# A change to a kernel

A Trainium2 kernel in Tile for eight cores. Each change is traced through the code before it is run; then its result is given, and at the end why.

## The inputs

From the reference program:

~~~python
D_MODEL = 1024
BATCH = 1
SEQ = 1024
DEPTH = 1
HEAD_DIM = 128
N_Q_HEADS = D_MODEL // HEAD_DIM
N_KV_HEADS = 2
D_ATTN = N_Q_HEADS * HEAD_DIM
D_KV = N_KV_HEADS * HEAD_DIM
WINDOW = 128
BLOCK = 128
ROPE_THETA = 10000.0
D_RNN = (5 * D_MODEL) // 4
RNN_BLOCK_W = 128
N_RNN_BLOCKS = D_RNN // RNN_BLOCK_W
CONV_W = 4
CONV_LEFT = 2
LRU_C = 8.0
N_DIRS = 2
ALPHA = (2.0 * DEPTH) ** 0.25
BETA = (8.0 * DEPTH) ** -0.25
LN_EPS = 1e-5
kernel_name = "hybrid_swa_rglru_deepnorm_encoder"
_drawn_inputs = setup_float32
def setup_float32(seed: int = 0) -> dict:
    key = jax.random.key(0)
    ks = jax.random.split(key, 20)
    total = 2 * D_ATTN + 2 * D_KV + 2 * D_RNN + 2 * D_MODEL
    f32 = jnp.float32
    x = jax.random.normal(ks[0], (BATCH, SEQ, D_MODEL), f32)
    col_scale = jnp.concatenate([
        jnp.ones((D_ATTN + D_KV,), f32),
        jnp.full((D_KV,), BETA, f32),
        jnp.ones((D_ATTN + 2 * D_RNN + 2 * D_MODEL,), f32)])
    w_in = jax.random.normal(ks[1], (DEPTH, D_MODEL, total), f32) * (D_MODEL ** -0.5) * col_scale
    b_in = 0.01 * jax.random.normal(ks[2], (DEPTH, total), f32)
    attn_sink = 0.5 * jax.random.normal(ks[3], (DEPTH, N_Q_HEADS), f32)
    conv_w = 0.5 * jax.random.normal(ks[4], (DEPTH, CONV_W, D_RNN), f32)
    conv_b = 0.01 * jax.random.normal(ks[5], (DEPTH, D_RNN), f32)
    gshape = (DEPTH, N_DIRS, N_RNN_BLOCKS, RNN_BLOCK_W, RNN_BLOCK_W)
    lru_wa = jax.random.normal(ks[6], gshape, f32) * (RNN_BLOCK_W ** -0.5)
    lru_ba = 0.01 * jax.random.normal(ks[7], (DEPTH, N_DIRS, D_RNN), f32)
    lru_wx = jax.random.normal(ks[8], gshape, f32) * (RNN_BLOCK_W ** -0.5)
    lru_bx = 0.01 * jax.random.normal(ks[9], (DEPTH, N_DIRS, D_RNN), f32)
    a_c = jax.random.uniform(ks[10], (DEPTH, N_DIRS, D_RNN), f32, 0.9, 0.999)
    a0 = a_c ** (1.0 / LRU_C)
    lru_lambda = jnp.log(a0) - jnp.log1p(-a0)
    w_branch_attn = jax.random.normal(ks[11], (DEPTH, D_ATTN, D_MODEL), f32) * (D_ATTN ** -0.5) * BETA
    w_branch_rnn = jax.random.normal(ks[12], (DEPTH, D_RNN, D_MODEL), f32) * (D_RNN ** -0.5) * BETA
    w_out = jax.random.normal(ks[13], (DEPTH, D_MODEL, D_MODEL), f32) * (D_MODEL ** -0.5) * BETA
    b_out = 0.01 * jax.random.normal(ks[14], (DEPTH, D_MODEL), f32)
    ln_gain = 1.0 + 0.02 * jax.random.normal(ks[15], (DEPTH, D_MODEL), f32)
    ln_bias = 0.02 * jax.random.normal(ks[16], (DEPTH, D_MODEL), f32)
    return {"x": x, "w_in": w_in, "b_in": b_in, "attn_sink": attn_sink,
            "conv_w": conv_w, "conv_b": conv_b, "lru_wa": lru_wa, "lru_ba": lru_ba,
            "lru_wx": lru_wx, "lru_bx": lru_bx, "lru_lambda": lru_lambda,
            "w_branch_attn": w_branch_attn, "w_branch_rnn": w_branch_rnn,
            "w_out": w_out, "b_out": b_out, "ln_gain": ln_gain, "ln_bias": ln_bias}
def setup_float32(seed=0):
    import zlib
    import numpy as np
    out = dict(_drawn_inputs(seed))
    spreads = {}
    factors = {'b_in': 6.366,
     'attn_sink': 22.57,
     'conv_b': 5.991,
     'lru_ba': 200.0,
     'lru_bx': 64.0,
     'w_branch_attn': 8.0,
     'b_out': 6.85,
     'ln_gain': 23.453,
     'ln_bias': 23.418}
    for name, (base, spread) in spreads.items():
        noise = np.random.default_rng([zlib.crc32(name.encode()), seed]).standard_normal(out[name].shape)
        drawn = base * np.exp(spread * noise) if base else spread * noise
        out[name] = __import__('jax').numpy.asarray(drawn.astype(out[name].dtype))
    for name, factor in factors.items():
        out[name] = (out[name] * factor).astype(out[name].dtype)
    return out
def setup_inputs():
    return {k: jnp.asarray(v).astype(jnp.bfloat16) for k, v in setup_float32(0).items()}
~~~

## The kernel

This version passes the check below. Parts that the changes do not touch are left out, as marked.

~~~python
import numpy as np
import ml_dtypes
import concourse.bass as bass
import concourse.tile as tile
from concourse import mybir
from concourse.libnrt import PhysicalAddress
from concourse.replica_groups import get_dma_mask_from_physical, logical_to_physical_core_id
AF = mybir.ActivationFunctionType
ALU = mybir.AluOpType
BF = mybir.dt.bfloat16
F32 = mybir.dt.float32
ENG = mybir.EngineType
ALPHA = 2.0 ** 0.25
SCALE = 128.0 ** -0.5
EPS = 1e-5
NEG = -1.0e30
NSEL = 216
def input_shard_spec():
    return {
        "attn_sink": (None, "hbm"),
        "conv_w": (None, None, "hbm"),
        "conv_b": (None, "hbm"),
# ... lines 23 to 30 left out
def _tables():
    half = 64
    inv = 10000.0 ** (-np.arange(half, dtype=np.float64) * (2.0 / 128.0))
    rope = np.zeros((4, 128, 2, 512), np.float32)
    mask = np.zeros((4, 128, 2, 384), np.float32)
# ... lines 36 to 39 left out
    small = np.zeros((4, 128, 128), np.float32)
# ... lines 41 to 56 left out
        mA = np.zeros((10, 4), np.float32)
# ... lines 58 to 70 left out
    ident = np.eye(128, dtype=np.float32)
    swap = np.roll(ident, 64, axis=1)
    sel = np.zeros((2, 128, NSEL), np.float32)
    for h in range(2):
# ... lines 75 to 79 left out
        for c, r in enumerate(brow):
            if c == 0:
                sel[h, r, 80:208] = 1.0
            else:
                sel[h, r, 207 + c] = 1.0
    return rope, mask, small, np.stack([ident, swap]), sel
def kernel(tc: tile.TileContext, ins: dict, outs: list) -> None:
    nc = tc.nc
    bf = ml_dtypes.bfloat16
    rope_np, mask_np, small_np, mats_np, sel_np = _tables()
    mask_np = -mask_np
# ... lines 91 to 93 left out
    mats_d = nc.inline_tensor(mats_np.astype(bf), name="matstab")
# ... lines 95 to 103 left out
    PS = bass.MemoryType.PSUM
    with tc.tile_pool(name="sb", bufs=1) as sb, tc.tile_pool(name="ps", bufs=6, space=PS) as ps, tc.tile_pool(name="tp", bufs=2, space=PS) as tpp, tc.tile_pool(name="wt", bufs=6) as wt_:
        ea_cm = tc.tile_pool(name="ea", bufs=1)
        ea = ea_cm.__enter__()
        warm = sb.tile([128, 1], F32, name="warm")
        c16 = sb.tile([128, 2], F32, name="c16")
# ... lines 110 to 112 left out
        junk = sb.tile([128, 512], BF, name="junk")
        nc.vector.memset(junk[:], 0.0)
        mats = sb.tile([128, 2, 128], BF, name="mats")
        nc.scalar.dma_start(out=mats[:], in_=mats_d[:, :, :].rearrange("m p f -> p m f"))
        ident = mats[:, 0, :]
        swap = mats[:, 1, :]
        idf = sb.tile([128, 128], F32, name="idf")
        xin = wt_.tile([128, 4, 1024], BF, name="xin", tag="w")
# ... lines 121 to 123 left out
        hx = ea.tile([3, 1024], BF, name="hx")
# ... lines 125 to 129 left out
        prow = sb.tile([111, 128], BF, name="prow")
        sel = sb.tile([128, NSEL], BF, name="sel")
# ... lines 132 to 136 left out
        def wload(name, col0, width, off, pieces=1):
            t = wt_.tile([128, 8, width], BF, name=name, tag="w")
            st_ = 8 // pieces
            for i in range(pieces):
                nc.sync.dma_start(out=t[:, i * st_:(i + 1) * st_, :], in_=w3[:, i * st_:(i + 1) * st_, bass.ds(off + col0, width)])
            return t
        wxr = wt_.tile([128, 8, 640], BF, name="wxr", tag="w")
# ... lines 144 to 149 left out
        small = sb.tile([128, 128], F32, name="small")
        nc.sync.dma_start(out=small[:], in_=small_d[bass.ds(g, 1), :, :].rearrange("o p f -> p (o f)"))
        wlru = ea.tile([128, 2, 2, 5, 128], BF, name="wlru")
# ... lines 153 to 158 left out
        wkk = sb.tile([128, 8, 128], BF, name="wkk")
        nc.sync.dma_start(out=wkk[:], in_=w3[:, :, bass.ds(h * 128 + 1024, 128)])
        wq = wload("wq", 0, 512, h * 512)
        rope = ea.tile([128, 2, 512], BF, name="rope")
        nc.sync.dma_start(out=rope[:], in_=rope_d[bass.ds(g, 1)].rearrange("o p a f -> p (o a) f"))
        wv = sb.tile([128, 8, 128], BF, name="wv")
        nc.sync.dma_start(out=wv[:], in_=w3[:, :, bass.ds(h * 128 + 1280, 128)])
        wma = wload("wma", 5120, 512, h * 512)
        mask = sb.tile([128, 2, 384], BF, name="mask")
        nc.sync.dma_start(out=mask[:], in_=mask_d[bass.ds(g, 1)].rearrange("o p a f -> p (o a) f"))
        sink = sb.tile([128, 4], F32, name="sink")
        sinkb = sb.tile([128, 4], BF, name="sinkb")
# ... lines 171 to 174 left out
        wba = wt_.tile([128, 4, 1024], BF, name="wba", tag="w")
        wbr = wt_.tile([128, 5, 1024], BF, name="wbr", tag="w")
        nc.sync.dma_start(out=wbr[:], in_=ins["w_branch_rnn"][0].rearrange("(k p) c -> p k c", p=128))
        nc.sync.dma_start(out=wba[:], in_=ins["w_branch_attn"][0].rearrange("(k p) c -> p k c", p=128))
        def late_loads():
            xres = lp.tile([128, 1024], BF, name="xres")
            gb = lp.tile([128, 3, 1024], BF, name="gb")
            nc.sync.dma_start(out=xres[:], in_=xs[bass.ds(pid * 128, 128), :])
            for i, nm_ in ((2, "b_out"), (0, "ln_gain"), (1, "ln_bias")):
                nc.sync.dma_start(out=gb[:, i, :], in_=ins[nm_][:, :].to_broadcast([128, 1024]))
            wo = []
            for c in range(2):
                t = wt_.tile([128, 8, 512], BF, name="wo%d" % c, tag="w")
                nc.sync.dma_start(out=t[:], in_=ins["w_out"][0].rearrange("(k p) c -> p k c", p=128)[:, :, c * 512:(c + 1) * 512])
                wo.append(t)
            return xres, gb, wo
        rc = sb.tile([20, 4, 128], F32, name="rc")
        smg = sb.tile([128, 2, 2, 2, 512], BF, name="smg")
        mrx = sb.tile([128, 1024], BF, name="mrx")
        yb = [sb.tile([128, 8, w_], BF, name="yb%d" % i_) for i_, w_ in enumerate((512, 512))]
        nc.gpsimd.memset(rc[:], 0.0)
        ones = sb.tile([111, 128], BF, name="ones")
        nc.gpsimd.memset(ones[:], 1.0)
        brow = sb.tile([111, 2, 512], BF, name="brow")
        for i in range(2):
            nc.gpsimd.tensor_mul(brow[:, i, :].rearrange("p (c f) -> p c f", c=4), prow[:, :].rearrange("p (o f) -> p o f", o=1).to_broadcast([111, 4, 128]), sel[0:111, 208 + i * 4:212 + i * 4].rearrange("p (c o) -> p c o", o=1).to_broadcast([111, 4, 128]))
        def psum():
            return ps.tile([128, 512], F32, name="acc", tag="acc")
        with tc.collective(replica_groups=[list(range(8))], shared_outs=[rc[:], smg[:], mrx[:], yb[0][:], yb[1][:]], sems=9) as cc:
            s_c, s_m, s_x, *s_y = cc.sems
            def send(arm, to, dst, src, sem):
                base = arm.logical - arm.logical % 8
                phys = logical_to_physical_core_id(base + to, arm.node_id_4)
                pa = PhysicalAddress.from_phys(phys, node_id=arm.node_id_4)
                m = get_dma_mask_from_physical(arm.pa.phys, phys)
                cc.remote_dma(dst, src, remote_sem=sem, pid=pa.pnc, routing_id=pa.rid, dma_engine_mask=m)
                return bin(m).count("1")
            ms = tc.manual_schedule(engines={ENG.PE, ENG.Activation, ENG.DVE, ENG.Pool})
            ms.__enter__()
            def spin(n):
                wp = tpp.tile([128, 512], F32, name="wp", tag="pt")
                for i in range(n):
                    nc.tensor.matmul(wp[:], lhsT=junk[:, 0:128], rhs=junk[:], start=True, stop=True)
            spin(7)
            xT = sb.tile([128, 8, 512], BF, name="xT")
            def xtrans(b):
                pt = tpp.tile([128, 8, 128], BF, name="pt", tag="pt")
                for k in range(8):
                    nc.tensor.transpose(pt[:, k, :], xin[:, b, k * 128:(k + 1) * 128], ident)
                lo_, hi_ = {0: (0, 126), 1: (128, 256), 2: (256, 384), 3: (385, 512)}[b]
                nc.vector.tensor_copy(xT[:, :, lo_:hi_], pt[:, :, lo_ - b * 128:hi_ - b * 128])
# ... lines 226 to 228 left out
            ph = ps.tile([128, 8, 4], BF, name="ph", tag="acc")
# ... lines 230 to 234 left out
            def xr_mm(k, n):
                nc.tensor.matmul(acc[n][:, 0:259], lhsT=wxr[:, k, n * 128:(n + 1) * 128], rhs=xT[:, k, 126:385], start=(k == 0), stop=(k == 7))
# ... lines 237 to 239 left out
            pp = tpp.tile([128, 80], F32, name="pp", tag="pt")
            nc.tensor.matmul(pp[:], lhsT=prow[:, :], rhs=sel[0:111, 0:80], start=True, stop=True)
            par = sb.tile([128, 80], F32, name="par")
            nc.vector.tensor_copy(par[:], pp[:])
            lam = par[:, 64:74]
            n4 = sb.tile([128, 10], F32, name="n4")
            lt = sb.tile([128, 10], F32, name="lt")
            lr = sb.tile([128, 10], F32, name="lr")
# ... lines 248 to 251 left out
            diag = ea.tile([128, 20, 128], BF, name="diag", tag="dq")
            for n in range(5):
                for jj in range(4):
                    c = jj * 5 + n
                    if n < 3:
                        nc.vector.tensor_scalar(diag[:, c, :], ident, par[:, 24 + c:25 + c], None, op0=ALU.mult)
                    else:
                        nc.scalar.activation(diag[:, c, :], ident, AF.Copy, scale=par[:, 24 + c:25 + c])
            phalf = sb.tile([128, 80], F32, name="phalf")
            bqs = sb.tile([128, 4], F32, name="bqs")
            nc.gpsimd.tensor_scalar(phalf[:], par[:], 0.5, None, op0=ALU.mult)
            nc.gpsimd.tensor_scalar(bqs[:], par[:, 0:4], -SCALE, None, op0=ALU.mult)
            nc.gpsimd.tensor_scalar(lr[:], lam, -1.0, 0.0, op0=ALU.mult, op1=ALU.max)
# ... lines 265 to 270 left out
            xr = ea.tile([128, 5, 260], BF, name="xr")
            for n in range(5):
# ... lines 273 to 275 left out
                nc.gpsimd.tensor_scalar(xr[:, n, 0:2], xr[:, n, 0:2], small[:, 0:1], None, op0=ALU.mult)
                nc.gpsimd.tensor_scalar(xr[:, n, 258:259], xr[:, n, 258:259], small[:, 1:2], None, op0=ALU.mult)
            xc = ea.tile([128, 5, 256], BF, name="xc")
            for n in range(5):
                pc = psum()
                for jj in range(4):
                    nc.tensor.matmul(pc[:, 0:256], lhsT=diag[:, jj * 5 + n, :], rhs=xr[:, n, jj:jj + 256], start=(jj == 0), stop=(jj == 3))
                nc.scalar.activation(xc[:, n, :], pc[:, 0:256], AF.Identity, bias=par[:, 19 + n:20 + n])
            a = sb.tile([128, 10, 256], F32, name="a")
            hs = sb.tile([128, 10, 256], BF, name="hs")
            tsum = sb.tile([128, 10], F32, name="tsum")
            wu = sb.tile([128, 10, 256], BF, name="wu")
            a2 = ea.tile([128, 10, 256], F32, name="a2")
            sq_ = ea.tile([128, 20, 128], BF, name="sq", tag="dq")
            sq = sq_[:].rearrange("p (n a) f -> p n (a f)", a=2)
            cs = sb.tile([128, 20], F32, name="cs")
            zero = sb.tile([128, 1], BF, name="zero")
            nc.gpsimd.memset(zero[:], 0.0)
            gts = {}
            def gate(d, n):
                u = d * 5 + n
                pg = psum()
                nc.tensor.matmul(pg[:, 0:256], lhsT=wlru[:, 0, d, n, :], rhs=xc[:, n, :], start=True, stop=True)
                nc.tensor.matmul(pg[:, 256:512], lhsT=wlru[:, 1, d, n, :], rhs=xc[:, n, :], start=True, stop=True)
                tr = ea.tile([128, 256], F32, name="tr", tag="tr", bufs=3)
                nc.scalar.activation(tr[:], pg[:, 0:256], AF.Tanh, scale=0.5, bias=phalf[:, 44 + u:45 + u], accum_out=tsum[:, u:u + 1])
                ti = ea.tile([128, 256], F32, name="ti", tag="ti", bufs=3)
                nc.scalar.activation(ti[:], pg[:, 256:512], AF.Tanh, scale=0.5, bias=phalf[:, 54 + u:55 + u])
                nc.gpsimd.tensor_scalar(a[:, u, :], tr[:], 1.0, n4[:, u:u + 1], op0=ALU.add, op1=ALU.mult)
                gts[u] = ti
            def gate_u(d, n):
                u = d * 5 + n
                nc.vector.scalar_tensor_tensor(wu[:, u, :], gts[u][:], 1.0, xc[:, n, :], op0=ALU.add, op1=ALU.mult)
            def scan(u, init):
                sl = slice(None) if u < 5 else slice(None, None, -1)
                nc.vector.tensor_tensor_scan(hs[:, u, sl], a[:, u, sl], wu[:, u, sl], init, op0=ALU.mult, op1=ALU.add)
            kT = sb.tile([128, 512], BF, name="kT")
            qT = sb.tile([128, 4, 256], BF, name="qT")
            kb_ = ea.tile([128, 512], BF, name="kb")
            qb_ = ea.tile([128, 4, 256], BF, name="qb")
            v = sb.tile([128, 4, 128], BF, name="v")
            hold = {}
            def k_proj():
                pk = psum()
                for k in range(8):
                    nc.tensor.matmul(pk[:], lhsT=wkk[:, k, :], rhs=xT[:, k, :], start=(k == 0), stop=(k == 7))
                hold["k"] = pk
            def k_evac():
                nc.vector.tensor_scalar(kb_[:], hold["k"][:], par[:, 4:5], None, op0=ALU.add)
            def k_swap():
                pk2 = psum()
                nc.tensor.matmul(pk2[:], lhsT=swap, rhs=kb_[:], start=True, stop=True)
                hold["k2"] = pk2
            def k_rope():
                pk2 = hold["k2"]
                t1 = ea.tile([128, 512], BF, name="rt1", tag="rt1", bufs=2)
                t2 = ea.tile([128, 512], BF, name="rt2", tag="rt2", bufs=2)
                nc.vector.tensor_mul(t1[:], kb_[:], rope[:, 0, :])
                nc.vector.tensor_mul(t2[:], pk2[:], rope[:, 1, :])
                nc.vector.tensor_add(kT[:], t1[:], t2[:])
            def v_proj():
                pv = psum()
                for b in range(4):
                    for k in range(8):
                        nc.tensor.matmul(pv[:, b * 128:(b + 1) * 128], lhsT=xT[:, k, b * 128:(b + 1) * 128], rhs=wv[:, k, :], start=(k == 0), stop=False)
                    nc.tensor.matmul(pv[:, b * 128:(b + 1) * 128], lhsT=sel[0:111, 80:208], rhs=prow[:, :], start=False, stop=True)
                hold["v"] = pv
            def v_evac():
                nc.scalar.copy(v[:].rearrange("p b f -> p (b f)"), hold["v"][:])
            def q_proj(hp):
                pq = psum()
                for i in range(2):
                    hd = hp * 2 + i
                    for k in range(8):
                        nc.tensor.matmul(pq[:, i * 256:(i + 1) * 256], lhsT=wq[:, k, hd * 128:(hd + 1) * 128], rhs=xT[:, k, 128:384], start=(k == 0), stop=(k == 7))
                hold["q%d" % hp] = pq
            def q_evac(hp):
                pq = hold["q%d" % hp]
                for i in range(2):
                    hd = hp * 2 + i
                    nc.vector.tensor_scalar(qb_[:, hd, :], pq[:, i * 256:(i + 1) * 256], -SCALE, bqs[:, hd:hd + 1], op0=ALU.mult, op1=ALU.add)
            def q_swap(hp):
                pq2 = psum()
                nc.tensor.matmul(pq2[:], lhsT=swap, rhs=qb_[:, hp * 2:hp * 2 + 2, :], start=True, stop=True)
                hold["p%d" % hp] = pq2
            def q_rope(hp):
                pq2 = hold["p%d" % hp]
                t1 = ea.tile([128, 512], BF, name="rt1", tag="rt1", bufs=2)
                t2 = ea.tile([128, 512], BF, name="rt2", tag="rt2", bufs=2)
                cosb = rope[:, 0:1, 128:384].to_broadcast([128, 2, 256])
                sinb = rope[:, 1:2, 128:384].to_broadcast([128, 2, 256])
                (nc.gpsimd if hp else nc.vector).tensor_mul(t1[:].rearrange("p (a f) -> p a f", a=2), qb_[:, hp * 2:hp * 2 + 2, :], cosb)
                nc.vector.tensor_mul(t2[:].rearrange("p (a f) -> p a f", a=2), pq2[:].rearrange("p (a f) -> p a f", a=2), sinb)
                nc.vector.tensor_add(qT[:, hp * 2:hp * 2 + 2, :].rearrange("p a f -> p (a f)"), t1[:], t2[:])
            d0 = slice(0, 5)
            d1 = slice(5, 10)
            for n in range(5):
                gate(0, n)
            xtrans(0)
            xtrans(3)
            k_proj()
            for n in range(4):
                gate_u(0, n)
            gate(1, 0)
            gate(1, 1)
            k_evac()
            gate_u(0, 4)
# ... lines 383 to 410 left out
            q_rope(1)
            nc.scalar.activation(sq[:, d1, :], a2[:, d1, :], AF.Sqrt, bias=c16[:, 0:1])
            v_evac()
            def scans_a():
                nc.vector.tensor_mul(wu[:, d0, :], sq[:, d0, :], wu[:, d0, :])
                nc.gpsimd.tensor_mul(wu[:, d1, :], sq[:, d1, :], wu[:, d1, :])
                for u in range(10):
                    scan(u, 0.0)
                nc.vector.tensor_copy(cs[:, 10:15], hs[:, 0:5, 255])
                nc.vector.tensor_copy(cs[:, 15:20], hs[:, 5:10, 0])
            csT = sb.tile([20, 128], F32, name="csT")
            def carry_send():
                pcs = tpp.tile([20, 128], F32, name="pcs", tag="pt")
                nc.tensor.transpose(pcs[:], cs[:], idf[:])
                nc.vector.tensor_copy(csT[:], pcs[:])
            def carry_post():
                for arm in tc.SwitchCoreId([ENG.Pool], n=128):
                    r = arm.logical % 8
                    for t in range(4):
                        to = 2 * t + r % 2
                        if to != r:
                            send(arm, to, rc[:, r // 2, :], csT[:], s_c)
            sgr = sb.tile([128, 5, 256], BF, name="sgr")
            sga = sb.tile([128, 4, 256], BF, name="sga")
            def silu_mm(*units):
                pg = psum()
                for half, (wt, n, bcol, dst) in enumerate(units):
                    for k in range(8):
                        nc.tensor.matmul(pg[:, half * 256:half * 256 + 256], lhsT=wt[:, k, n * 128:(n + 1) * 128], rhs=xT[:, k, 128:384], start=(k == 0), stop=(k == 7))
                for half, (wt, n, bcol, dst) in enumerate(units):
                    nc.scalar.activation(dst[:, n, :], pg[:, half * 256:half * 256 + 256], AF.Silu, bias=par[:, bcol:bcol + 1])
            ur = [(wgr, n, 14 + n, sgr) for n in range(5)]
            ua = [(wga, n, 5 + n, sga) for n in range(4)]
            smine = sb.tile([128, 2, 2, 512], BF, name="smine")
            def sig(b, i):
                wt = (wma, wmr)[i]
                pm = psum()
                for k in range(8):
                    nc.tensor.matmul(pm[:], lhsT=xT[:, k, (1 + b) * 128:(2 + b) * 128], rhs=wt[:, k, :], start=(k == 0), stop=False)
                nc.tensor.matmul(pm[:], lhsT=ones[:], rhs=brow[:, i, :], start=False, stop=True)
                tm = sb.tile([128, 512], BF, name="tm", tag="tm", bufs=2)
                nc.scalar.activation(tm[:], pm[:], AF.Tanh, scale=0.5)
                nc.gpsimd.tensor_scalar(smine[:, b, i, :], tm[:], 0.5, 0.5, op0=ALU.mult, op1=ALU.add)
            ag = sb.tile([128, 4, 256], BF, name="ag")
            atn = {}
            def scores_init(b):
                nm = sb.tile([128, 4], F32, name="nm", tag="nm", bufs=2)
                rs = sb.tile([128, 4], F32, name="rs", tag="rs", bufs=2)
                es = sb.tile([128, 4], F32, name="es", tag="es", bufs=2)
                p = sb.tile([128, 4, 384], BF, name="p", tag="p", bufs=2)
                atn[b] = (p, rs, es, nm)
            def scores_mm(b):
                hold["s%d" % b] = []
                for hd in range(4):
                    s_ = psum()
                    nc.tensor.matmul(s_[:, 0:384], lhsT=qT[:, hd, b * 128:(b + 1) * 128], rhs=kT[:, b * 128:b * 128 + 384], start=True, stop=True)
                    hold["s%d" % b].append(s_)
            def softmax(b):
                p, rs, es, nm = atn[b]
                for hd in range(4):
                    s_ = hold["s%d" % b][hd]
                    sm = sb.tile([128, 384], F32, name="sm", tag="sm", bufs=3)
                    nc.vector.tensor_tensor_reduce(out=sm[:], in0=s_[:, 0:384], in1=mask[:, b, :], scale=1.0, scalar=sink[:, hd:hd + 1], op0=ALU.add, op1=ALU.min, accum_out=nm[:, hd:hd + 1])
                    nc.scalar.activation(p[:, hd, :], sm[:], AF.Exp, scale=-1.0, bias=nm[:, hd:hd + 1], accum_out=rs[:, hd:hd + 1])
                nc.vector.tensor_sub(es[:], nm[:], sink[:])
                nc.scalar.activation(es[:], es[:], AF.Exp)
            def norm(b):
                p, rs, es, nm = atn[b]
                nc.vector.tensor_add(rs[:], rs[:], es[:])
                nc.vector.reciprocal(rs[:], rs[:])
                dg = lp.tile([128, 4, 128], BF, name="dg", tag="dg", bufs=2)
                for hd in range(4):
                    nc.vector.tensor_scalar(dg[:, hd, :], ident, rs[:, hd:hd + 1], None, op0=ALU.mult)
                atn[b] = (p, dg)
            def attend(b):
                p, dg = atn[b]
                po = psum()
                pTs = []
                for kb in range(3):
                    pt = tpp.tile([128, 4, 128], F32, name="ptp", tag="pt")
                    for hd in range(4):
                        nc.tensor.matmul(pt[:, hd, :], lhsT=p[:, hd, kb * 128:(kb + 1) * 128], rhs=dg[:, hd, :], start=True, stop=True)
                    pT = lp.tile([128, 512], BF, name="pT", tag="pT", bufs=3)
                    nc.scalar.copy(pT[:], pt[:].rearrange("p a f -> p (a f)"))
                    pTs.append(pT)
                hold["po%d" % b] = (po, pTs)
            def attend2(b):
                po, pTs = hold["po%d" % b]
                for kb in range(3):
                    nc.tensor.matmul(po[:], lhsT=v[:, b + kb, :], rhs=pTs[kb][:], start=(kb == 0), stop=(kb == 2))
            def attend3(b):
                po, pTs = hold["po%d" % b]
                nc.vector.tensor_mul(ag[:, :, b * 128:(b + 1) * 128], po[:].rearrange("p (a f) -> p a f", a=4), sga[:, :, b * 128:(b + 1) * 128])
            def carry_wait():
                for arm in tc.SwitchCoreId([ENG.Pool], n=128):
                    r = arm.logical % 8
                    tot = 0
                    for t in range(4):
                        to = 2 * t + r % 2
                        if to != r:
                            phys = logical_to_physical_core_id(arm.logical - r + to, arm.node_id_4)
                            tot += bin(get_dma_mask_from_physical(phys, arm.pa.phys)).count("1")
                    cc.wait_inc(s_c, tot, acquire=[rc[:]])
            def carries():
                af = lp.tile([128, 10, 4], F32, name="af")
                ef = lp.tile([128, 10, 4], F32, name="ef")
                prc = tpp.tile([128, 4, 20], F32, name="prc", tag="pt")
                for t in range(4):
                    nc.tensor.transpose(prc[:, t, :], rc[:, t, :], idf[0:20, 0:20])
                nc.vector.tensor_mul(af[:], prc[:, :, 0:10].rearrange("p s k -> p k s"), small[:, 8:48].rearrange("p (k s) -> p k s", s=4))
                nc.vector.tensor_add(af[:], af[:], small[:, 48:88].rearrange("p (k s) -> p k s", s=4))
                nc.vector.tensor_mul(ef[:], prc[:, :, 10:20].rearrange("p s k -> p k s"), small[:, 88:128].rearrange("p (k s) -> p k s", s=4))
                caf = ca[:].rearrange("p k s -> p (k s)")
                aff = af[:].rearrange("p k s -> p (k s)")
                eff = ef[:].rearrange("p k s -> p (k s)")
                nc.vector.tensor_tensor_scan(caf[:, 0:20], aff[:, 0:20], eff[:, 0:20], 0.0, op0=ALU.mult, op1=ALU.add)
                nc.vector.tensor_tensor_scan(caf[:, 20:40][:, ::-1], aff[:, 20:40][:, ::-1], eff[:, 20:40][:, ::-1], 0.0, op0=ALU.mult, op1=ALU.add)
            def correct(n):
                scan(n, ca[:, n, 3:4])
                scan(5 + n, ca[:, 5 + n, 0:1])
                hb = lp.tile([128, 256], BF, name="hb", tag="hb", bufs=2)
                nc.vector.tensor_add(hb[:], hs[:, n, :], hs[:, 5 + n, :])
                nc.vector.tensor_mul(rT[:, n, :], hb[:], sgr[:, n, :])
            def smg_send(b):
                for arm in tc.SwitchCoreId([ENG.Pool], n=128):
                    r = arm.logical % 8
                    for to in (r, r ^ 1):
                        lb = 0 if b != to % 2 else 1
                        send(arm, to, smg[:, r % 2, lb].rearrange("p b c -> p (b c)"), smine[:, b].rearrange("p b c -> p (b c)"), s_m)
            def smg_wait():
                for arm in tc.SwitchCoreId([ENG.Pool], n=128):
                    r = arm.logical % 8
                    tot = 0
                    for to in (r, r ^ 1):
                        phys = logical_to_physical_core_id(arm.logical - r + to, arm.node_id_4)
                        tot += 2 * bin(get_dma_mask_from_physical(phys, arm.pa.phys)).count("1")
                    cc.wait_inc(s_m, tot, acquire=[smg[:]])
            nc.gpsimd.tensor_scalar(sink[:], sinkb[:], -1.0, None, op0=ALU.mult)
            sig(0, 0)
            scores_init(0)
            scores_mm(0)
            softmax(0)
            scans_a()
            sig(0, 1)
            sig(1, 0)
            scores_init(1)
            scores_mm(1)
            sig(1, 1)
            silu_mm(ur[0], ur[1])
            carry_send()
            carry_post()
            smg_send(0)
            smg_send(1)
            ea_cm.__exit__(None, None, None)
            lp_cm = tc.tile_pool(name="lp", bufs=1)
            lp = lp_cm.__enter__()
            ca = lp.tile([128, 10, 4], F32, name="ca")
            rT = lp.tile([128, 5, 256], BF, name="rT")
            xres, gb, wo = late_loads()
            norm(0)
            softmax(1)
            attend(0)
            silu_mm(ur[2], ur[3])
            norm(1)
            silu_mm(ur[4], ua[0])
            attend2(0)
            carry_wait()
            carries()
            attend(1)
            silu_mm(ua[1], ua[2])
            silu_mm(ua[3])
            attend2(1)
            for n in range(5):
                correct(n)
            attend3(0)
            attend3(1)
            smg_wait()
            xb = lp.tile([128, 1024], F32, name="xb")
            nc.gpsimd.tensor_scalar(xb[:], xres[:], ALPHA, None, op0=ALU.mult)
            nc.gpsimd.tensor_add(xb[:], xb[:], gb[:, 2, :])
            nc.scalar.activation(warm[:], c16[:, 0:1], AF.Sqrt)
            mp = lp.tile([128, 2, 1024], BF, name="mp")
            mAs = {}
            def off(lb):
                return first if lb == 0 else (first * (-1) + 128)
            def branch_r(lb, c):
                pR = psum()
                for k in range(5):
                    nc.tensor.matmul(pR[:], lhsT=rT[:, k, bass.ds(off(lb), 128)], rhs=wbr[:, k, c * 512:(c + 1) * 512], start=(k == 0), stop=(k == 4))
                mA = lp.tile([128, 512], BF, name="mA", tag="mA", bufs=4)
                nc.vector.tensor_mul(mA[:], pR[:], smg[:, c, lb, 1, :])
                mAs[lb, c] = mA
            def branch_a_mm(lb, c):
                pA = psum()
                for k in range(4):
                    nc.tensor.matmul(pA[:], lhsT=ag[:, k, bass.ds(off(lb), 128)], rhs=wba[:, k, c * 512:(c + 1) * 512], start=(k == 0), stop=(k == 3))
                return pA
            def branch_a(lb, c):
                pA = branch_a_mm(lb, c)
                mR = lp.tile([128, 512], BF, name="mR", tag="mR", bufs=2)
                nc.vector.tensor_mul(mR[:], pA[:], smg[:, c, lb, 0, :])
                nc.vector.tensor_add(mp[:, lb, c * 512:(c + 1) * 512], mAs[lb, c][:], mR[:])
            branch_r(0, 0)
            branch_r(0, 1)
            branch_a(0, 0)
            branch_a(0, 1)
            for arm in tc.SwitchCoreId([ENG.Pool], n=128):
                r = arm.logical % 8
                tot = send(arm, r ^ 1, mrx[:], mp[:, 0, :], s_x)
                cc.wait_inc(s_x, tot, acquire=[mrx[:]])
            branch_r(1, 0)
            branch_r(1, 1)
            pA = [branch_a_mm(1, c) for c in range(2)]
            for c in range(2):
                nc.vector.tensor_add(mAs[1, c][:], mAs[1, c][:], mrx[:, c * 512:(c + 1) * 512])
            spin(4)
            mT = lp.tile([128, 8, 128], BF, name="mT")
            pt = tpp.tile([128, 8, 128], BF, name="pt", tag="pt")
            for c in range(2):
                mR = lp.tile([128, 512], BF, name="mR", tag="mR", bufs=2)
                nc.vector.tensor_mul(mR[:], pA[c][:], smg[:, c, 1, 0, :])
                nc.vector.tensor_add(mp[:, 1, c * 512:(c + 1) * 512], mAs[1, c][:], mR[:])
                for k in range(4 * c, 4 * c + 4):
                    nc.tensor.transpose(pt[:, k, :], mp[:, 1, k * 128:(k + 1) * 128], ident)
            spin(4)
            nc.scalar.copy(mT[:, 0:4, :], pt[:, 0:4, :])
            nc.scalar.copy(mT[:, 4:8, :], pt[:, 4:8, :])
            z = lp.tile([128, 1024], F32, name="z")
            bn = lp.tile([128, 4, 6], F32, name="bn")
            for c in range(4):
                pz = psum()
                for k in range(8):
                    nc.tensor.matmul(pz[:, 0:256], lhsT=mT[:, k, :], rhs=wo[c // 2][:, k, (c % 2) * 256:(c % 2) * 256 + 256], start=(k == 0), stop=(k == 7))
                nc.vector.tensor_add(z[:, c * 256:(c + 1) * 256], xb[:, c * 256:(c + 1) * 256], pz[:, 0:256])
                nc.vector.bn_stats(bn[:, c, :], z[:, c * 256:(c + 1) * 256])
            mv = lp.tile([128, 2], F32, name="mv")
            nc.vector.bn_aggr(mv[:], bn[:])
            rstd = lp.tile([128, 2], F32, name="rstd")
            nc.scalar.activation(rstd[:, 0:1], mv[:, 1:2], AF.Sqrt, bias=c16[:, 1:2])
            nc.vector.reciprocal(rstd[:, 1:2], rstd[:, 0:1])
            nmr = lp.tile([128, 1], F32, name="nmr")
            nc.vector.tensor_scalar(nmr[:], mv[:, 0:1], rstd[:, 1:2], -1.0, op0=ALU.mult, op1=ALU.mult)
            cut = [slice(0, 512), slice(512, 1024)]
            zn = [lp.tile([128, 512], BF, name="zn%d" % c) for c in range(2)]
            y = [lp.tile([128, 512], BF, name="y%d" % c) for c in range(2)]
            nc.scalar.activation(zn[1][:], z[:, cut[1]], AF.Identity, scale=rstd[:, 1:2], bias=nmr[:])
            nc.vector.tensor_scalar(zn[0][:], z[:, cut[0]], mv[:, 0:1], rstd[:, 1:2], op0=ALU.subtract, op1=ALU.mult)
            for c in range(2):
                nc.vector.tensor_mul(zn[c][:], zn[c][:], gb[:, 0, cut[c]])
                nc.vector.tensor_add(y[c][:], zn[c][:], gb[:, 1, cut[c]])
            tier = (0, 0, 1, 1, 2, 2, 2, 2).__getitem__
# ... lines 662 to 681 left out
~~~

## The check

Each version is built for the chip and then run in the instruction-level simulator with its race detector on. The run must end, and the outputs must be finite and agree with the reference within bounds. A version can fail by a data race, a semaphore race, a deadlock, NaN or inf, wrong values, a read of memory that it has not written, or a refusal by the build. The simulator fills memory that was never written with NaN and refuses most reads of bytes that still belong to an earlier tile. Tile gives a tile its slot at its first write; tiles of one tag take their slots in the order in which the code first writes them, while other ready work may be reordered; a deadlock over slots is found when the kernel is built. The race detector takes semaphore waits and drains, with what follows from them, as order. Queue order serves between TensorE's matmuls and transposes, except in the row-tile case below; on another engine it does not order a compute instruction's write after an earlier compute instruction's read, whatever the distance. It also counts as data races, when nothing orders them, two engines on one PSUM bank and 32-partition quadrant, reads included; two matmuls from different row tiles of one tiling mode into one bank and quadrant; and two Pool instructions in which different Q7 cores both read or both write the same 16 partitions, the cores being counted from each operand's start partition. A wait on an engine's compute instruction covers its earlier compute instructions. Most reads of SBUF or PSUM bytes last written under another tensor's name are refused, padding included.

## Change 1, to the kernel above

~~~diff
--- before.py
+++ after.py
@@ -82,7 +82,9 @@
                 sel[h, r, 80:208] = 1.0
             else:
                 sel[h, r, 207 + c] = 1.0
-    return rope, mask, small, np.stack([ident, swap]), sel
+    ah = np.float32(ml_dtypes.bfloat16(ALPHA))
+    al = np.float32(ALPHA - float(ah))
+    return rope, mask, small, np.stack([ident, swap, ident * ah, ident * al]), sel
 def kernel(tc: tile.TileContext, ins: dict, outs: list) -> None:
     nc = tc.nc
     bf = ml_dtypes.bfloat16
@@ -112,8 +114,8 @@
         nc.scalar.activation(warm[:], c16[:, 0:1], AF.Exp)
         junk = sb.tile([128, 512], BF, name="junk")
         nc.vector.memset(junk[:], 0.0)
-        mats = sb.tile([128, 2, 128], BF, name="mats")
-        nc.scalar.dma_start(out=mats[:], in_=mats_d[:, :, :].rearrange("m p f -> p m f"))
+        mats = sb.tile([128, 4, 128], BF, name="mats")
+        nc.scalar.dma_start(out=mats[:, 0:2, :], in_=mats_d[0:2, :, :].rearrange("m p f -> p m f"))
         ident = mats[:, 0, :]
         swap = mats[:, 1, :]
         idf = sb.tile([128, 128], F32, name="idf")
@@ -178,16 +180,20 @@
         nc.sync.dma_start(out=wba[:], in_=ins["w_branch_attn"][0].rearrange("(k p) c -> p k c", p=128))
         def late_loads():
             xres = lp.tile([128, 1024], BF, name="xres")
-            gb = lp.tile([128, 3, 1024], BF, name="gb")
+            gb = lp.tile([128, 2, 1024], BF, name="gb")
+            bo = lp.tile([1, 1024], BF, name="bo")
+            nc.vector.memset(xres[:, 0:1], 0.0)
             nc.sync.dma_start(out=xres[:], in_=xs[bass.ds(pid * 128, 128), :])
-            for i, nm_ in ((2, "b_out"), (0, "ln_gain"), (1, "ln_bias")):
-                nc.sync.dma_start(out=gb[:, i, :], in_=ins[nm_][:, :].to_broadcast([128, 1024]))
+            nc.sync.dma_start(out=mats[:, 2:4, :], in_=mats_d[2:4, :, :].rearrange("m p f -> p m f"))
+            nc.sync.dma_start(out=bo[:], in_=ins["b_out"][:, :])
             wo = []
             for c in range(2):
                 t = wt_.tile([128, 8, 512], BF, name="wo%d" % c, tag="w")
                 nc.sync.dma_start(out=t[:], in_=ins["w_out"][0].rearrange("(k p) c -> p k c", p=128)[:, :, c * 512:(c + 1) * 512])
                 wo.append(t)
-            return xres, gb, wo
+            for i, nm_ in enumerate(("ln_gain", "ln_bias")):
+                nc.sync.dma_start(out=gb[:, i, :], in_=ins[nm_][:, :].to_broadcast([128, 1024]))
+            return xres, gb, bo, wo
         rc = sb.tile([20, 4, 128], F32, name="rc")
         smg = sb.tile([128, 2, 2, 2, 512], BF, name="smg")
         mrx = sb.tile([128, 1024], BF, name="mrx")
@@ -253,10 +259,7 @@
             for n in range(5):
                 for jj in range(4):
                     c = jj * 5 + n
-                    if n < 3:
-                        nc.vector.tensor_scalar(diag[:, c, :], ident, par[:, 24 + c:25 + c], None, op0=ALU.mult)
-                    else:
-                        nc.scalar.activation(diag[:, c, :], ident, AF.Copy, scale=par[:, 24 + c:25 + c])
+                    nc.vector.tensor_scalar(diag[:, c, :], ident, par[:, 24 + c:25 + c], None, op0=ALU.mult)
             phalf = sb.tile([128, 80], F32, name="phalf")
             bqs = sb.tile([128, 4], F32, name="bqs")
             nc.gpsimd.tensor_scalar(phalf[:], par[:], 0.5, None, op0=ALU.mult)
@@ -276,7 +279,7 @@
                 nc.gpsimd.tensor_scalar(xr[:, n, 0:2], xr[:, n, 0:2], small[:, 0:1], None, op0=ALU.mult)
                 nc.gpsimd.tensor_scalar(xr[:, n, 258:259], xr[:, n, 258:259], small[:, 1:2], None, op0=ALU.mult)
             xc = ea.tile([128, 5, 256], BF, name="xc")
-            for n in range(5):
+            def conv(n):
                 pc = psum()
                 for jj in range(4):
                     nc.tensor.matmul(pc[:, 0:256], lhsT=diag[:, jj * 5 + n, :], rhs=xr[:, n, jj:jj + 256], start=(jj == 0), stop=(jj == 3))
@@ -369,14 +372,21 @@
                 nc.vector.tensor_add(qT[:, hp * 2:hp * 2 + 2, :].rearrange("p a f -> p (a f)"), t1[:], t2[:])
             d0 = slice(0, 5)
             d1 = slice(5, 10)
-            for n in range(5):
-                gate(0, n)
+            conv(0)
+            conv(1)
+            for n in range(2, 5):
+                gate(0, n - 2)
+                conv(n)
+            gate_u(0, 0)
+            gate(0, 3)
+            gate_u(0, 1)
+            gate(0, 4)
+            gate_u(0, 2)
             xtrans(0)
             xtrans(3)
+            gate(1, 0)
+            gate_u(0, 3)
             k_proj()
-            for n in range(4):
-                gate_u(0, n)
-            gate(1, 0)
             gate(1, 1)
             k_evac()
             gate_u(0, 4)
@@ -411,9 +421,10 @@
             q_rope(1)
             nc.scalar.activation(sq[:, d1, :], a2[:, d1, :], AF.Sqrt, bias=c16[:, 0:1])
             v_evac()
-            def scans_a():
+            def wu_mul():
                 nc.vector.tensor_mul(wu[:, d0, :], sq[:, d0, :], wu[:, d0, :])
                 nc.gpsimd.tensor_mul(wu[:, d1, :], sq[:, d1, :], wu[:, d1, :])
+            def scans_a():
                 for u in range(10):
                     scan(u, 0.0)
                 nc.vector.tensor_copy(cs[:, 10:15], hs[:, 0:5, 255])
@@ -469,7 +480,7 @@
                 p, rs, es, nm = atn[b]
                 for hd in range(4):
                     s_ = hold["s%d" % b][hd]
-                    sm = sb.tile([128, 384], F32, name="sm", tag="sm", bufs=3)
+                    sm = sb.tile([128, 384], F32, name="sm", tag="sm", bufs=4)
                     nc.vector.tensor_tensor_reduce(out=sm[:], in0=s_[:, 0:384], in1=mask[:, b, :], scale=1.0, scalar=sink[:, hd:hd + 1], op0=ALU.add, op1=ALU.min, accum_out=nm[:, hd:hd + 1])
                     nc.scalar.activation(p[:, hd, :], sm[:], AF.Exp, scale=-1.0, bias=nm[:, hd:hd + 1], accum_out=rs[:, hd:hd + 1])
                 nc.vector.tensor_sub(es[:], nm[:], sink[:])
@@ -490,7 +501,7 @@
                     pt = tpp.tile([128, 4, 128], F32, name="ptp", tag="pt")
                     for hd in range(4):
                         nc.tensor.matmul(pt[:, hd, :], lhsT=p[:, hd, kb * 128:(kb + 1) * 128], rhs=dg[:, hd, :], start=True, stop=True)
-                    pT = lp.tile([128, 512], BF, name="pT", tag="pT", bufs=3)
+                    pT = lp.tile([128, 512], BF, name="pT", tag="pT", bufs=6)
                     nc.scalar.copy(pT[:], pt[:].rearrange("p a f -> p (a f)"))
                     pTs.append(pT)
                 hold["po%d" % b] = (po, pTs)
@@ -525,12 +536,14 @@
                 eff = ef[:].rearrange("p k s -> p (k s)")
                 nc.vector.tensor_tensor_scan(caf[:, 0:20], aff[:, 0:20], eff[:, 0:20], 0.0, op0=ALU.mult, op1=ALU.add)
                 nc.vector.tensor_tensor_scan(caf[:, 20:40][:, ::-1], aff[:, 20:40][:, ::-1], eff[:, 20:40][:, ::-1], 0.0, op0=ALU.mult, op1=ALU.add)
-            def correct(n):
+            hbs = {}
+            def rescan(n):
                 scan(n, ca[:, n, 3:4])
                 scan(5 + n, ca[:, 5 + n, 0:1])
-                hb = lp.tile([128, 256], BF, name="hb", tag="hb", bufs=2)
-                nc.vector.tensor_add(hb[:], hs[:, n, :], hs[:, 5 + n, :])
-                nc.vector.tensor_mul(rT[:, n, :], hb[:], sgr[:, n, :])
+                hbs[n] = lp.tile([128, 256], BF, name="hb", tag="hb", bufs=3)
+                nc.gpsimd.tensor_add(hbs[n][:], hs[:, n, :], hs[:, 5 + n, :])
+            def rnn_out(n):
+                nc.vector.tensor_mul(rT[:, n, :], hbs[n][:], sgr[:, n, :])
             def smg_send(b):
                 for arm in tc.SwitchCoreId([ENG.Pool], n=128):
                     r = arm.logical % 8
@@ -550,99 +563,114 @@
             scores_init(0)
             scores_mm(0)
             softmax(0)
-            scans_a()
+            wu_mul()
             sig(0, 1)
-            sig(1, 0)
             scores_init(1)
             scores_mm(1)
+            softmax(1)
+            scans_a()
+            sig(1, 0)
+            smg_send(0)
             sig(1, 1)
+            smg_send(1)
             silu_mm(ur[0], ur[1])
             carry_send()
             carry_post()
-            smg_send(0)
-            smg_send(1)
             ea_cm.__exit__(None, None, None)
             lp_cm = tc.tile_pool(name="lp", bufs=1)
             lp = lp_cm.__enter__()
             ca = lp.tile([128, 10, 4], F32, name="ca")
             rT = lp.tile([128, 5, 256], BF, name="rT")
-            xres, gb, wo = late_loads()
+            xres, gb, bo, wo = late_loads()
             norm(0)
-            softmax(1)
+            norm(1)
+            silu_mm(ur[2], ur[3])
             attend(0)
-            silu_mm(ur[2], ur[3])
-            norm(1)
             silu_mm(ur[4], ua[0])
-            attend2(0)
             carry_wait()
             carries()
             attend(1)
             silu_mm(ua[1], ua[2])
+            attend2(0)
             silu_mm(ua[3])
             attend2(1)
-            for n in range(5):
-                correct(n)
-            attend3(0)
-            attend3(1)
             smg_wait()
-            xb = lp.tile([128, 1024], F32, name="xb")
-            nc.gpsimd.tensor_scalar(xb[:], xres[:], ALPHA, None, op0=ALU.mult)
-            nc.gpsimd.tensor_add(xb[:], xb[:], gb[:, 2, :])
             nc.scalar.activation(warm[:], c16[:, 0:1], AF.Sqrt)
             mp = lp.tile([128, 2, 1024], BF, name="mp")
             mAs = {}
+            pA = {}
+            pR = {}
             def off(lb):
                 return first if lb == 0 else (first * (-1) + 128)
-            def branch_r(lb, c):
-                pR = psum()
-                for k in range(5):
-                    nc.tensor.matmul(pR[:], lhsT=rT[:, k, bass.ds(off(lb), 128)], rhs=wbr[:, k, c * 512:(c + 1) * 512], start=(k == 0), stop=(k == 4))
+            def branch_a(lb, c):
+                pA[lb, c] = psum()
+                for k in range(4):
+                    nc.tensor.matmul(pA[lb, c][:], lhsT=ag[:, k, bass.ds(off(lb), 128)], rhs=wba[:, k, c * 512:(c + 1) * 512], start=(k == 0), stop=(k == 3))
+            def merge_a(lb, c):
                 mA = lp.tile([128, 512], BF, name="mA", tag="mA", bufs=4)
-                nc.vector.tensor_mul(mA[:], pR[:], smg[:, c, lb, 1, :])
+                nc.vector.tensor_mul(mA[:], pA[lb, c][:], smg[:, c, lb, 0, :])
                 mAs[lb, c] = mA
-            def branch_a_mm(lb, c):
-                pA = psum()
-                for k in range(4):
-                    nc.tensor.matmul(pA[:], lhsT=ag[:, k, bass.ds(off(lb), 128)], rhs=wba[:, k, c * 512:(c + 1) * 512], start=(k == 0), stop=(k == 3))
-                return pA
-            def branch_a(lb, c):
-                pA = branch_a_mm(lb, c)
+            def merge_r(lb, c):
                 mR = lp.tile([128, 512], BF, name="mR", tag="mR", bufs=2)
-                nc.vector.tensor_mul(mR[:], pA[:], smg[:, c, lb, 0, :])
+                nc.vector.tensor_mul(mR[:], pR[lb, c][:], smg[:, c, lb, 1, :])
                 nc.vector.tensor_add(mp[:, lb, c * 512:(c + 1) * 512], mAs[lb, c][:], mR[:])
-            branch_r(0, 0)
-            branch_r(0, 1)
-            branch_a(0, 0)
-            branch_a(0, 1)
+            blocks = [(lb, c) for lb in range(2) for c in range(2)]
+            rescan(0)
+            rescan(1)
+            rnn_out(0)
+            attend3(0)
+            rescan(2)
+            rnn_out(1)
+            attend3(1)
+            for lb, c in blocks:
+                branch_a(lb, c)
+            rescan(3)
+            rnn_out(2)
+            merge_a(0, 0)
+            rescan(4)
+            rnn_out(3)
+            merge_a(0, 1)
+            merge_a(1, 0)
+            rnn_out(4)
+            merge_a(1, 1)
+            for lb, c in blocks:
+                pR[lb, c] = psum()
+            for k in range(5):
+                for lb, c in blocks:
+                    nc.tensor.matmul(pR[lb, c][:], lhsT=rT[:, k, bass.ds(off(lb), 128)], rhs=wbr[:, k, c * 512:(c + 1) * 512], start=(k == 0), stop=(k == 4))
+            for c in range(2):
+                merge_r(0, c)
             for arm in tc.SwitchCoreId([ENG.Pool], n=128):
                 r = arm.logical % 8
                 tot = send(arm, r ^ 1, mrx[:], mp[:, 0, :], s_x)
                 cc.wait_inc(s_x, tot, acquire=[mrx[:]])
-            branch_r(1, 0)
-            branch_r(1, 1)
-            pA = [branch_a_mm(1, c) for c in range(2)]
+            cols = [slice(0, 512), slice(512, 768), slice(768, 1024)]
+            pz = [psum() for _ in range(3)]
+            for c in range(3):
+                w_ = cols[c].stop - cols[c].start
+                nc.tensor.matmul(pz[c][:, 0:w_], lhsT=mats[:, 2, :], rhs=xres[:, cols[c]], start=True, stop=False)
+                nc.tensor.matmul(pz[c][:, 0:w_], lhsT=mats[:, 3, :], rhs=xres[:, cols[c]], start=False, stop=False)
+                nc.tensor.matmul(pz[c][:, 0:w_], lhsT=ones[0:1, :], rhs=bo[:, cols[c]], start=False, stop=False)
+            mT = lp.tile([128, 8, 128], BF, name="mT")
+            pts = [tpp.tile([128, 4, 128], F32, name="ptm", tag="pt") for _ in range(2)]
             for c in range(2):
-                nc.vector.tensor_add(mAs[1, c][:], mAs[1, c][:], mrx[:, c * 512:(c + 1) * 512])
-            spin(4)
-            mT = lp.tile([128, 8, 128], BF, name="mT")
-            pt = tpp.tile([128, 8, 128], BF, name="pt", tag="pt")
+                merge_r(1, c)
+                for k in range(4):
+                    nc.tensor.matmul(pts[c][:, k, :], lhsT=mp[:, 1, (4 * c + k) * 128:(4 * c + k + 1) * 128], rhs=ident, start=(k == 0), stop=False)
             for c in range(2):
-                mR = lp.tile([128, 512], BF, name="mR", tag="mR", bufs=2)
-                nc.vector.tensor_mul(mR[:], pA[c][:], smg[:, c, 1, 0, :])
-                nc.vector.tensor_add(mp[:, 1, c * 512:(c + 1) * 512], mAs[1, c][:], mR[:])
-                for k in range(4 * c, 4 * c + 4):
-                    nc.tensor.transpose(pt[:, k, :], mp[:, 1, k * 128:(k + 1) * 128], ident)
-            spin(4)
-            nc.scalar.copy(mT[:, 0:4, :], pt[:, 0:4, :])
-            nc.scalar.copy(mT[:, 4:8, :], pt[:, 4:8, :])
-            z = lp.tile([128, 1024], F32, name="z")
-            bn = lp.tile([128, 4, 6], F32, name="bn")
-            for c in range(4):
-                pz = psum()
+                for k in range(4):
+                    nc.tensor.matmul(pts[c][:, k, :], lhsT=mrx[:, (4 * c + k) * 128:(4 * c + k + 1) * 128], rhs=ident, start=False, stop=(k == 3))
+                if c == 0:
+                    nc.vector.tensor_copy(mT[:, 0:4, :], pts[c][:])
+                else:
+                    nc.scalar.copy(mT[:, 4:8, :], pts[c][:])
+            bn = lp.tile([128, 3, 6], F32, name="bn")
+            for c in range(3):
+                w_ = cols[c].stop - cols[c].start
+                o_ = cols[c].start % 512
                 for k in range(8):
-                    nc.tensor.matmul(pz[:, 0:256], lhsT=mT[:, k, :], rhs=wo[c // 2][:, k, (c % 2) * 256:(c % 2) * 256 + 256], start=(k == 0), stop=(k == 7))
-                nc.vector.tensor_add(z[:, c * 256:(c + 1) * 256], xb[:, c * 256:(c + 1) * 256], pz[:, 0:256])
-                nc.vector.bn_stats(bn[:, c, :], z[:, c * 256:(c + 1) * 256])
+                    nc.tensor.matmul(pz[c][:, 0:w_], lhsT=mT[:, k, :], rhs=wo[c and 1][:, k, o_:o_ + w_], start=False, stop=(k == 7))
+                nc.vector.bn_stats(bn[:, c, :], pz[c][:, 0:w_])
             mv = lp.tile([128, 2], F32, name="mv")
             nc.vector.bn_aggr(mv[:], bn[:])
             rstd = lp.tile([128, 2], F32, name="rstd")
@@ -653,8 +681,9 @@
             cut = [slice(0, 512), slice(512, 1024)]
             zn = [lp.tile([128, 512], BF, name="zn%d" % c) for c in range(2)]
             y = [lp.tile([128, 512], BF, name="y%d" % c) for c in range(2)]
-            nc.scalar.activation(zn[1][:], z[:, cut[1]], AF.Identity, scale=rstd[:, 1:2], bias=nmr[:])
-            nc.vector.tensor_scalar(zn[0][:], z[:, cut[0]], mv[:, 0:1], rstd[:, 1:2], op0=ALU.subtract, op1=ALU.mult)
+            for c in (1, 2):
+                nc.scalar.activation(zn[1][:, c * 256 - 256:c * 256], pz[c][:, 0:256], AF.Identity, scale=rstd[:, 1:2], bias=nmr[:])
+            nc.vector.tensor_scalar(zn[0][:], pz[0][:], mv[:, 0:1], rstd[:, 1:2], op0=ALU.subtract, op1=ALU.mult)
             for c in range(2):
                 nc.vector.tensor_mul(zn[c][:], zn[c][:], gb[:, 0, cut[c]])
                 nc.vector.tensor_add(y[c][:], zn[c][:], gb[:, 1, cut[c]])
~~~

### Trace

1. The diff, in order.
 - `_tables`: two matrices are added, so `mats_np` becomes [4,128,128].
 - `mats` grows to [128,4,128]; the first DMA fills 0:2 and `late_loads` fills 2:4.
 - `late_loads`: `gb` has 2 rows, `bo` [1,1024] is new, `xres` gets a one-column memset, and the `wo` loads precede the `gb` loads.
 - `diag`: all 20 blocks on VectorE.
 - `conv` becomes a function, interleaved with `gate` and `gate_u` (tags acc, ti, tr).
 - `scans_a` is split; `sm` gets 4 buffers, `pT` 6.
 - `correct` becomes `rescan` (the sum on Pool, `hb` with 3 buffers) and `rnn_out`.
 - `softmax(1)`, `smg_send` and `norm(1)` move earlier; `attend2(0)` moves later.
 - Tail: the branches are regrouped; `pz` is preloaded with residual and bias; `mrx` is added in PSUM; `xb` and `z` go away; `bn` has 3 chunks.

2. `mats`. Does the second half reach its reader? `mats_d[2:4]` lands in `mats[:, 2:4, :]` by a sync DMA, read by `lhsT=mats[:, 2, :]` and `mats[:, 3, :]`. These are tracked reads of a written range. `ident` and `swap` use slices 0 and 1, which that DMA does not touch. ALPHA = 1.18921; `ah` is its bf16 value and `al` the remainder, so the two products sum to ALPHA*x to bf16-of-remainder accuracy. The `_tables` body is partly left out, but the return line is printed.

3. `sq_` shares tag "dq" (one slot) with `diag`, and `conv` now runs after `sq_ = ea.tile(...)`. Is `diag` lost early? A slot is given at the first write. `sq` is first written by a Sqrt, the printed one coming after `q_rope(1)`; `diag`'s last read is `conv(4)`, in the loop before `xtrans(0)`. The order remains diag, then sq.

4. Tag ti, 3 slots. gate(0,0), (0,1), (0,2) take slots 0, 1, 2. `gate_u(0, 0)` precedes `gate(0, 3)` (slot 0); `gate_u(0, 1)` precedes `gate(0, 4)` (slot 1); `gate_u(0, 2)` precedes `gate(1, 0)` (slot 2); `gate_u(0, 3)` precedes `gate(1, 1)` (slot 0). Every release is earlier in the code than the write that needs it. `gate(0, n - 2)` at n=2 reads `xc[:, 0, :]`, written by `conv(0)`; at n=4 it reads xc 2, from the trip n=2; gates 3 and 4 come after the loop. The lines after `gate_u(0, 4)` are left out.

5. Tag acc, 6 banks, middle part. sig(0,0) takes 1, the scores of b=0 take 4, sig(0,1) takes 1; the four of b=1 need sig(0,0) and three scores released, and their tanh and reduces come earlier in the code. `softmax(1)` comes before sig(1,0), which frees banks. `po` is created in `attend` but first written in `attend2`, so it holds no bank meanwhile. No cycle.

6. `softmax(1)` before `norm(0)`: are the statistics of b=0 overwritten? `nm`, `rs`, `es` and `p` each have bufs=2, one per b. `dg` has 2 buffers for two norms. `pT`: attend(0) and attend(1) make 3+3 = 6 before attend2(0) frees any; bufs=6 holds exactly that. The `pt` tag has two banks, each copied by ScalarE inside its loop trip; `prc` in between is consumed in `carries`.

7. Cross-core order. Pool now issues smg_send(0), smg_send(1), carry_post, carry_wait, smg_wait. All sends precede the waits on every core, so no core waits for a send placed behind its own wait. smg_send(0) needs `smine[:, 0]`, written after sig(0,0) and sig(0,1), both earlier. `s_m` still counts two sends from each of r and r^1, and the wait takes the whole total. The later Pool write of `smine[:, 1, 1]` touches other bytes.

8. `rescan`: Pool adds `hs` 0 and 5 after VectorE scans, and VectorE reads `hb`. Pool touches only SBUF here. Slots: rescan 0, 1, 2 take three; rescan(3) follows rnn_out(0), rescan(4) follows rnn_out(1). Pool stands behind smg_wait, which depends only on the earlier sends. `cs` was copied before the second scans rewrite `hs`, both on VectorE under Tile's dependencies.

9. Tail banks. Four `pA`, then four `pR`: 8 > 6. The first `pR` write comes after all `merge_a` calls, which free all four pA. `attend3(0)` and `attend3(1)`, which free both `po`, precede `branch_a`. Then pR holds 4, and `pz` takes 2 free banks plus one from pR(0,0), released by `merge_r(0, 0)` already in the code. `merge_r(1, c)` needs no later PE work. The send of `mp[:, 0, :]` depends only on merge_r(0,·), so the `s_x` exchange does not circle.

10. `pts`: does `start=(k == 0)` with later blocks `start=False` read stale data? The tile is 4*128*4 = 2048 bytes, one bank. Per the Trainium skill's PSUM page, the first matmul clears the bits of the whole bank over all four quadrants; k=1, 2, 3 find clear bits and overwrite their own columns; the `mrx` matmuls with start=False find set bits and add. No second start falls in that bank. The simulator follows the bits, so stale words are not added. Result: (mp1 + mrx) transposed, as lhsT is the data and rhs the identity.

11. `pz`: start on the alpha product, then two more, then eight with stop at k=7; one group per bank. The bias matmul has K=1: `ones[0:1, :]` and `bo`, both at partition 0, bf16. Does it race as another row tile? Both it and the K=128 matmuls start at row 0, and each bank has only one K=1 matmul, so there are not two different row tiles of one tiling mode. How a 32-row tile following a 128-row one is judged the Trainium skill does not say outright; it remains a small doubt.

12. Columns: c=0 takes wo[0] 0:512; c=1 takes wo[1] 0:256; c=2 takes wo[1] 256:512. `bn_stats` reads one PSUM input of at most 512. Chunks are 512, 256, 256: a plain average of three means would be wrong, while six values per chunk leave room for counts. The Trainium skill does not describe bn_aggr; a small doubt. VectorE reads pz[0] while ScalarE reads pz[1] and pz[2]: different banks. pts[0] goes to VectorE while PE writes pts[1]: also different banks.

13. Loads. The memset of `xres[:, 0:1]` precedes the full DMA, which overwrites it under Tile's ordering. `b_out[:, :]` is [1,1024], matching `bo`. placeholder Space: sb gains 512 + 1536 bytes; lp loses 4096 (xb), 4096 (z) and 2048 (gb) and gains 2048 (bo), 3072 (pT) and 512 (hb). The visible tiles during ea add to about 205,200 bytes against about 208 KiB; the left-out tiles prevent an exact sum.

14. No printed line breaks order, slots or arithmetic. The riskiest new access is the start=False first write in `pts`, closed by `start=(k == 0)` clearing that bank. Remaining doubts are the K=1 matmul inside a K=128 group, the unequal statistic chunks, and space. The forecast is a pass.

Verdict before the run: it passes the check (chance of passing: 79 in 100).

### Result

The version passed the check.

## Why change 1 passed

A near version deadlocked:

~~~text
concourse.bass_interp.DeadlockException: Deadlock detected!
Tile pT_1896 (needed by I-1897, InstTensorCopy from kernel.py::505) is waiting for a slot of tag 'pT' (without tag= or offset=, a tile's tag is its name) of pool 'lp' (bufs=3); all of that tag's slots are held by pT_1714, pT_1721, pT_1728.
Tile ptp_1905 (needed by I-1906, InstMatmult from kernel.py::503) is waiting for a slot of tag 'pt' of pool 'tp' (bufs=2); all of that tag's slots are held by ptp_1891, ptp_1898.
If the tiles on a line above must be live at the same time, raise bufs= for their tag or give some of them another tag.
[cut]
~~~

From that version to this one:

~~~diff
--- before.py
+++ after.py
@@ -502,5 +502,5 @@
                     for hd in range(4):
                         nc.tensor.matmul(pt[:, hd, :], lhsT=p[:, hd, kb * 128:(kb + 1) * 128], rhs=dg[:, hd, :], start=True, stop=True)
-                    pT = lp.tile([128, 512], BF, name="pT", tag="pT", bufs=3)
+                    pT = lp.tile([128, 512], BF, name="pT", tag="pT", bufs=6)
                     nc.scalar.copy(pT[:], pt[:].rearrange("p a f -> p (a f)"))
                     pTs.append(pT)
@@ -657,8 +657,8 @@
                 merge_r(1, c)
                 for k in range(4):
-                    nc.tensor.matmul(pts[c][:, k, :], lhsT=mp[:, 1, (4 * c + k) * 128:(4 * c + k + 1) * 128], rhs=ident, start=True, stop=False)
+                    nc.tensor.matmul(pts[c][:, k, :], lhsT=mp[:, 1, (4 * c + k) * 128:(4 * c + k + 1) * 128], rhs=ident, start=(k == 0), stop=False)
             for c in range(2):
                 for k in range(4):
-                    nc.tensor.matmul(pts[c][:, k, :], lhsT=mrx[:, (4 * c + k) * 128:(4 * c + k + 1) * 128], rhs=ident, start=False, stop=True)
+                    nc.tensor.matmul(pts[c][:, k, :], lhsT=mrx[:, (4 * c + k) * 128:(4 * c + k + 1) * 128], rhs=ident, start=False, stop=(k == 3))
                 if c == 0:
                     nc.vector.tensor_copy(mT[:, 0:4, :], pts[c][:])
~~~

The easiest place to break was `attend2(0)`, which now comes after `attend(1)`. Each `attend` writes three `pT` tiles, and only `attend2` reads them, so six are live at once. `pT = lp.tile([128, 512], BF, name="pT", tag="pT", bufs=6)` holds exactly 3 + 3.

The near version had `bufs=3`. Its message shows that: the tag is held by pT_1714, pT_1721 and pT_1728. Tiles of one tag are first written in code order, so these are the three of `attend(0)`, and pT_1896, the first of `attend(1)`, finds no slot. Its copy would have emptied a `pt` bank, so ptp_1891 and ptp_1898 stay held and ptp_1905 waits too. The readers that would free the three stand later in the code, behind those matmuls on TensorE. The message shows the rule that a tag has only `bufs` slots; Tile releases a slot only after every access to its tile.

The second difference is `start=(k == 0)` and `stop=(k == 3)` in `pts`. The Trainium skill's PSUM page says a start clears the written-bits of the whole bank, so on a chip, with `start=True` on every k, blocks 0 to 2 would have lost their bits and the `mrx` matmuls would have overwritten them instead of adding. The near version never ran, so that is not run.

On a chip. No chip run of this version is shown, and a pass in the simulator leaves that open.

The trace in hindsight. The forecast was right. Step 6 decided it: "attend(0) and attend(1) make 3+3 = 6 before attend2(0) frees any; bufs=6 holds exactly that". Step 10 closed the bank's written-bits correctly, with one start per bank.

Step 8 is false at "Pool stands behind smg_wait". By default `cc.wait_inc` only declares that the semaphore will gain a count and holds no engine; this core's later accesses to `smg` wait for it, and the `hb` sums on Pool do not. Step 7 likewise reads these calls as waits that Pool executes; its finding that nothing circles stands.

Step 13's listed amounts recount correctly. It omits only `bn`, whose contents shrink from 96 to 72 bytes, which padding to 32 bytes hides. Its total of about 205,200 bytes is slightly high: the printed tiles recount to about 204,600 bytes with padding.

Step 3 and step 4 rested partly on left-out lines around the Sqrt and after `gate_u(0, 4)`. The pass settles, for the simulator, the doubts about the K=1 matmul, the unequal `bn_stats` chunks and space.

To carry over. When a change moves the consumer of a tagged tile behind the next producer call, count the tiles live between first write and last read against `bufs`. When several blocks of one PSUM bank, on the same quadrants, accumulate later, allow one start, on the first block.
